# A change to a kernel

A Trainium2 kernel in raw Bass. Each change is traced through the code before it is run; then its result is given, and at the end why.

## The inputs

From the reference program:

~~~python
D_MODEL = 1024
BATCH = 1
SEQ = 256
DEPTH = 2
CHUNK = 64
Q_BLOCK = 128
HEAD_DIM = 64
FOX_HEADS = 6
SB_HEADS = 6
FOX_WIDTH = FOX_HEADS * HEAD_DIM
SB_WIDTH = SB_HEADS * HEAD_DIM
MIX_WIDTH = D_MODEL
SSM_WIDTH = MIX_WIDTH - FOX_WIDTH - SB_WIDTH
SSM_GROUP = 16
SSM_GROUPS = SSM_WIDTH // SSM_GROUP
SSM_STATE = 64
D_FF = 3584
N_EXPERTS = 8
TOP_K = 2
N_DENSE_LAYERS = (DEPTH + 1) // 2
N_MOE_LAYERS = DEPTH // 2
EPS = 1e-6
PROJ_SIZES = (
    FOX_WIDTH, FOX_WIDTH, FOX_WIDTH, FOX_HEADS,
    SB_WIDTH, SB_WIDTH, SB_WIDTH,
    SSM_WIDTH,
)
PROJ_WIDTH = sum(PROJ_SIZES)
PROJ_SPLITS = [int(v) for v in np.cumsum(PROJ_SIZES)[:-1]]
kernel_name = "hybrid_fox_stickbreak_s5_moe_trunk"
~~~

The reference program's inputs, by name, type and shape:

~~~text
x: float32 [1, 256, 1024]
attn_norm: float32 [2, 1024]
ffn_norm: float32 [2, 1024]
w_in: float32 [2, 1024, 2566]
b_forget: float32 [2, 6]
fox_q_norm: float32 [2, 64]
fox_k_norm: float32 [2, 64]
ssm_a_re: float32 [2, 16, 64]
ssm_a_im: float32 [2, 16, 64]
ssm_log_dt: float32 [2, 16]
ssm_b_re: float32 [2, 16, 64, 16]
ssm_b_im: float32 [2, 16, 64, 16]
ssm_c_re: float32 [2, 16, 16, 64]
ssm_c_im: float32 [2, 16, 16, 64]
ssm_d: float32 [2, 256]
ssm_w_glu: float32 [2, 256, 256]
ssm_b_glu: float32 [2, 256]
out_norm: float32 [2, 1024]
w_out: float32 [2, 1024, 1024]
dense_w_gate: float32 [1, 1024, 3584]
dense_w_up: float32 [1, 1024, 3584]
dense_w_down: float32 [1, 3584, 1024]
moe_w_router: float32 [1, 1024, 8]
moe_w_gate: float32 [1, 8, 1024, 3584]
moe_w_up: float32 [1, 8, 1024, 3584]
moe_w_down: float32 [1, 8, 3584, 1024]
~~~

## The kernel

This version passes the check below. Parts that the changes do not touch are left out, as marked.

~~~python
import math
from contextlib import ExitStack
import numpy as np
import concourse.bass as bass
from concourse import mybir
F32 = mybir.dt.float32
F32R = mybir.dt.float32r
I32 = mybir.dt.int32
ALU = mybir.AluOpType
ACT = mybir.ActivationFunctionType
AX = mybir.AxisListType
P = 128
SEQ = 256
D_MODEL = 1024
DEPTH = 2
D_FF = 3584
# ... lines 17 to 19 left out
SSM_WIDTH = 256
EXPERTS = 8
EPS = 1e-6
TILES = SEQ // P
KD = D_MODEL // P
BANK = 512
F_CHUNK = 512
F_CHUNKS = D_FF // F_CHUNK
F_SUBS = F_CHUNK // P
BIG_NEG = -1e30
_E = 3 * HEADS_WIDTH + HEADS
PROJ_WIDTH = _E + 3 * HEADS_WIDTH + SSM_WIDTH
CH_SU = (PROJ_WIDTH - SSM_WIDTH, SSM_WIDTH)
# ... lines 33 to 39 left out
SU, FQ, FK, FVG, SQ, SK, SV = range(7)
# ... lines 41 to 47 left out
U_FFN = U_CHUNK * F_CHUNKS
# ... lines 49 to 57 left out
C_EPS = C_TROW + SEQ
# ... lines 59 to 61 left out
S_GA, S_GF, S_GO = 0, KD, 2 * KD
S_ARE, S_AIM, S_LDT = 3 * KD, 4 * KD, 5 * KD
S_DSK, S_BGL = 6 * KD, 6 * KD + 2
# ... lines 65 to 71 left out
TWO_PI_A = 6.28125
TWO_PI_B = round((TWO_PI - TWO_PI_A) * 2 ** 20) / 2 ** 20
TWO_PI_C = TWO_PI - TWO_PI_A - TWO_PI_B
# ... lines 75 to 80 stand in the diff
OUT_BANKS = (0, 1, 3, 4)
MIX_PARTS = ((2, (0, 1)), (2, (2,)), (6, (3, 4)), (7, (5,)))
ROUND_12 = 1.5 * 2.0 ** 11
MOE_SEMS = ("gate", "up", "silu", "h", "t", "hhi", "hlo", "y", "ysb")
def trunk(nc, x_d, consts_d, small_d, b_d, c_d, wglu_d, w_in_d, w_out_d,
          dg_d, du_d, dd_d, wr_d, mg_d, mu_d, md_d, out_d):
    ctx = ExitStack()
    with ctx:
# ... lines 89 to 109 left out
        x = keep("x", [P, TILES, D_MODEL])
        consts = keep("consts", [P, C_WIDTH])
        small = keep("small", [P, DEPTH, S_WIDTH])
        stat = keep("stat", [P, 64])
# ... lines 114 to 130 left out
        h = keep("h", [P, TILES, D_MODEL])
# ... lines 132 to 135 left out
        su, e = over(at_h, "su", [P, TILES, SSM_WIDTH])
# ... lines 137 to 144 left out
        wglu = keep("wglu", [P, 2, SSM_WIDTH])
# ... lines 146 to 169 left out
        d_sg, e = over(e, "d_sg", [P, F_SUBS, SEQ])
        d_h, e = over(e, "d_h", [P, F_SUBS, SEQ])
        d_hi, e = over(e, "d_hi", [P, 2, F_SUBS, SEQ], F32R)
        d_lo, e = over(e, "d_lo", [P, 2, F_SUBS, SEQ], F32R)
# ... lines 174 to 179 left out
        m_y, e = over(e, "m_y", [P, D_MODEL])
# ... lines 181 to 186 left out
        pb = ctx.enter_context(nc.psum_tensor("pb", [P, 8, BANK], F32))
        x_in, const_in, small_in, bmat_in, cmat_in, wglu_in, wr_in, out_done = map(sem, (
            "x_in", "const_in", "small_in", "bmat_in", "cmat_in", "wglu_in", "wr_in", "out_done"))
# ... lines 190 to 196 stand in the diff
         foxT_ready, fT_copied, logits_ready, fox_max, fox_p, pT_ready, pT_even, pT_odd,
# ... lines 198 to 204 stand in the diff
            "foxT_ready fT_copied logits_ready fox_max fox_p pT_ready pT_even pT_odd "
            "foxy_ready foxy_done z_ready sb_l sp_ready a_ready at_ready sby_ready sby_done "
            "mix_sq mix_sum mix_rstd mix_ready mixT_ready x_done tab_ang tab_sin "
# ... lines 208 to 226 left out
        eps = consts[:, C_EPS:C_EPS + 1]
# ... lines 228 to 233 left out
        def steps(first=False, last=False):
            for c in range(F_CHUNKS):
# ... lines 236 to 239 left out
        def out_done_at(n):
            return 2 * (U_FFN0, U_L1, U_MOE)[n]
# ... lines 242 to 244 left out
        def _(sp):
            def small_loads(layer):
                if layer:
                    sp.wait_ge(x_done, 4)
# ... lines 249 to 265 left out
            def out_loads(layer):
                w = w_out_d[layer].rearrange("(k p) n -> p k n", p=P)
                for j in range(U_OUT):
                    k = OUT_K_ORDER[2 * j]
                    load(u_attn(layer) + U_IN + j, w[:, k:k + 2, :], D_MODEL)
# ... lines 271 to 280 left out
            for layer in range(DEPTH):
                attn_loads(layer)
                out_loads(layer)
                if layer == 0:
                    u = U_FFN0
                    for c in range(F_CHUNKS + 1):
                        if c < F_CHUNKS:
# ... lines 288 to 291 left out
                        if c:
                            for j in range(2):
                                load(u, down_src(dd_d, c - 1, j), D_MODEL)
# ... lines 295 to 297 left out
            def item_loads(u0, slot0, gate, up, down, prev_down):
                j = 0
                for c, before in steps():
# ... lines 301 to 304 left out
                    w, b = (down, before) if c else (prev_down, F_CHUNKS - 1)
                    if w is not None:
                        for i in range(2):
                            load(u0 + j, down_src(w, b, i), D_MODEL, (slot0 + j) % RAW)
# ... lines 309 to 321 left out
            for j in range(2):
                load(last * U_BODY + (U_BODY + U_BASE1 + j), down_src(of(md_d, ex), F_CHUNKS - 1, j), D_MODEL,
# ... lines 324 to 329 left out
        def _(act):
            A = nc.scalar.activation
            n_link = [0]
            def link(ins):
                n_link[0] += 1
                ins.then_inc(act_seq, 1)
                act.wait_ge(act_seq, n_link[0])
            def exp_ln_table():
                nc.scalar.preload_act_table_set("natural_log_exp_and_others")
            def hi(g, n, slot=None, uslot=None, uses=None):
# ... lines 340 to 343 left out
                                16 * (u // RAW + 1) if uses is None else uses)
                if not isinstance(g, int) or g >= RING:
                    act.wait_ge(halves_used, g - RING + 1)
# ... lines 347 to 369 stand in the diff
                    act.wait_ge(tab_ang, 5 * layer + 1)
                    A(s5s[:, 8, :], s5s[:, 6, :], ACT.Sin, scale=TWO_PI * (1 - 2e-7)).then_inc(s5_trig, 1)
                    A(s5s[:, 9, :], s5s[:, 6, :], ACT.Sin, scale=math.pi).then_inc(s5_trig, 1)
                ks = slice(2 * q, 2 * q + 2)
                act.wait_ge(tab_ang, 5 * layer + q + 2)
                link(A(tabc[:, ks], ang[:, ks], ACT.Sin, scale=math.pi))
                A(tabs[:, ks], rnd[:, ks], ACT.Sin, scale=TWO_PI * (1 - 2e-7))
                link(A(tabc[:, ks], tabc[:, ks], ACT.Square))
                A(tabc[:, ks], tabc[:, ks], ACT.Copy, scale=-2.0, bias=1.0).then_inc(tab_ready, 1)
            def s5_exps(layer):
                if layer:
                    act.wait_ge(s5_y, 2 * layer)
                link(A(s5s[:, 0, :], col(layer, S_LDT, KD), ACT.Exp))
                act.wait_ge(act_seq, n_link[0])
                for k in range(KD):
                    last = A(s5s[:, 1, k:k + 1], s5s[:, 0, k:k + 1], ACT.Exp, scale=col(layer, S_ARE + k))
                last.then_inc(s5_exp, 1)
            def attention(layer):
# ... lines 388 to 393 left out
                def square(j, b):
                    act.wait_ge(halves_used, proj_done(L, j))
                    if j == FK:
                        act.wait_ge(qk_sum, 2 * L + 1)
                    A(fsq[:], pb[:, b:b + 2, 0:HEADS_WIDTH], ACT.Square).then_inc(qk_sq, 1)
                def rstd(j):
                    act.wait_ge(qk_sum, 2 * L + j)
                    o = 12 * (j - 1)
                    link(A(stat2[:, 24 + o:36 + o], stat2[:, o:o + 12], ACT.Ln, scale=1.0 / HEAD_DIM, bias=eps))
                    A(stat2[:, o:o + 12], stat2[:, 24 + o:36 + o], ACT.Exp, scale=-0.5).then_inc(qk_rstd, 1)
# ... lines 404 to 410 stand in the diff
                his(FQ, 2, 3)
                if L == 0:
# ... lines 413 to 416 left out
                A(uT[:].rearrange("p m s -> p (m s)"), pb[:, 4, :], ACT.Copy).then_inc(uT_copied, 1)
# ... lines 418 to 424 left out
                rstd(FQ)
# ... lines 426 to 428 left out
                rstd(FK)
                his(SQ, 1, 2, 3)
                act.wait_ge(halves_used, proj_done(L, FVG))
                A(fv[:], pb[:, 2:4, 0:HEADS_WIDTH], ACT.Copy).then_inc(fv_copied, 1)
# ... lines 433 to 435 left out
                link(A(gatel[:], gatel[:], ACT.Exp, scale=-1.0))
                A(gatel[:], gatel[:], ACT.Ln, bias=1.0).then_inc(gate_l, 1)
                his(SK, 2, 3)
                act.wait_ge(halves_used, proj_done(L, SQ))
                A(sqT[:, 0:2, :], pb[:, 0:2, 0:SEQ], ACT.Copy, scale=HEAD_DIM ** -0.5).then_inc(sq_copied, 1)
                A(sqT[:, 2, :], pb[:, 4, 0:SEQ], ACT.Copy, scale=HEAD_DIM ** -0.5).then_inc(sq_copied, 1)
                his(SV)
                act.wait_ge(halves_used, proj_done(L, SK))
                A(skT[:, 0:2, :], pb[:, 2:4, 0:SEQ], ACT.Copy).then_inc(sk_copied, 1)
                A(skT[:, 2, :], pb[:, 4, 0:SEQ], ACT.Copy).then_inc(sk_copied, 1)
                hi(g0 + 2 * U_IN, D_MODEL)
                hi(g0 + 2 * U_IN + 1, D_MODEL)
                act.wait_ge(halves_used, proj_done(L, SV))
                A(sv[:], pb[:, 0:2, 0:HEADS_WIDTH], ACT.Copy).then_inc(sv_copied, 1)
                act.wait_ge(s5_y, 2 * L + 2)
                A(s5g[:], s5y[:], ACT.Gelu_apprx_tanh).then_inc(s5_gelu, 1)
                hi(g0 + 2 * U_IN + 2, D_MODEL)
                act.wait_ge(glu_ready, L + 1)
                for m in range(2):
                    A(s5sg[:, m, :], pb[:, 2, m * SEQ:(m + 1) * SEQ], ACT.Sigmoid,
                      bias=col(L, S_BGL + m)).then_inc(glu_sig, 1)
                exp_ln_table()
                def sb_softplus(b):
# ... lines 459 to 462 left out
                    link(A(sb_u[:], sb_u[:], ACT.Exp, scale=-1.0))
                    A(sb_u[:], sb_u[:], ACT.Ln, bias=1.0).then_inc(sb_l, 1)
                def sb_weights(b):
# ... lines 466 to 468 left out
                    A(sb_a[:], pb[:, 5:8, 0:3 * P], ACT.Exp).then_inc(at_ready, 1)
                def fox_probs(grp):
                    act.wait_ge(fox_max, 3 * L + grp + 1)
                    for j in range(2):
                        hd = 2 * grp + j
                        bank = FOX_BANKS[grp] + j
                        for t in range(TILES):
                            o, n = (0, P) if t == 0 else (P, 2 * P)
                            last = A(pf[:, hd, o:o + n], pb[:, bank, o:o + n], ACT.Exp,
                                     bias=fox_nmax[:, grp, t, j:j + 1], accum_out=fox_rs[:, t, hd:hd + 1])
                    last.then_inc(fox_p, 1)
                def pT_copy(hd):
                    act.wait_ge(pT_ready, HEADS * L + hd + 1)
                    A(pT[:, hd, :], pb[:, 3, 0:3 * P], ACT.Copy).then_inc(pT_even, 1)
                def mix_rms(m):
                    act.wait_ge(foxy_done if m == 0 else sby_done, (L + 1) * (m + 1))
                    w = HEADS_WIDTH
                    A(sqtmp[:, :, m * w:(m + 1) * w], ymix[:, :, m * w:(m + 1) * w], ACT.Square).then_inc(mix_sq, 1)
                    act.wait_ge(mix_sum, 2 * L + m + 1)
                    o = 12 * m
                    link(A(stat2[:, 24 + o:36 + o], stat2[:, o:o + 12], ACT.Ln, scale=1.0 / HEAD_DIM, bias=eps))
                    A(stat2[:, o:o + 12], stat2[:, 24 + o:36 + o], ACT.Exp, scale=-0.5).then_inc(mix_rstd, 1)
                def mix_his(part):
                    act.wait_ge(mixT_ready, 4 * L + part + 1)
                    for i, k in enumerate(MIX_PARTS[part][1]):
                        A(act_hi[:, k, :], pb[:, MIX_PARTS[part][0], i * SEQ:(i + 1) * SEQ], ACT.Copy,
                          scale=col(L, S_GO + k)).then_inc(mix_hi, 1)
# ... lines 496 to 500 left out
                A(s5q[:], s5y[:], ACT.Square).then_inc(s5_sq, 1)
# ... lines 502 to 505 left out
                link(A(s5m[:].rearrange("p m s -> p (m s)"), pb[:, 2, :], ACT.Ln, bias=eps))
                A(s5m[:], s5m[:], ACT.Exp, scale=-0.5).then_inc(s5_rstd, 1)
# ... lines 508 to 510 left out
                for m in range(2):
                    A(act_hi[:, 6 + m, :], s5q[:, m, :], ACT.Copy, scale=col(L, S_GO + 6 + m)).then_inc(mix_hi, 1)
                hi(g0 + 2 * U_IN + 3, D_MODEL)
# ... lines 514 to 516 left out
                hi(g0 + 2 * U_IN + 4, D_MODEL)
                mix_his(1)
                hi(g0 + 2 * U_IN + 5, D_MODEL)
                mix_rms(1)
                mix_his(2)
                mix_his(3)
# ... lines 523 to 539 stand in the diff
                            trig(1, j // 2)
                if c:
                    for j in range(4):
                        hi(g, HALF)
                        g += 1
                if c < F_CHUNKS:
                    act.wait_ge(halves_used, ffn_done(2 * U_FFN0, c, 1, True))
# ... lines 547 to 551 left out
                if c < F_CHUNKS:
                    act.wait_ge(d_hf, c + 1)
                    if c >= 2:
# ... lines 555 to 564 stand in the diff
            nc.scalar.preload_act_table(ACT.Silu)
            def item(i, first):
                j = [0]
# ... lines 568 to 579 left out
                def xg_hi_split(after):
                    act.wait_ge(m_staged, after)
                    A(xg_hi[:], stage[:], ACT.Copy).then_inc(m_xghi, 1)
                if first:
                    xg_hi_split(2)
                for c, before in steps():
                    q = i * F_CHUNKS + c
                    his(4)
                    if c == 1 and not first:
                        act.wait_ge(halves_used, ffn_done(g0, 0, 2, False))
                        A(m_y[:], pb[:, 4:6, :], ACT.Copy).then_inc(m_ysb, 1)
                    his(4)
                    if c or not first:
                        act.wait_ge(m_T, q)
                        A(m_hi[:, before % 2 if c else 0], pb[:, 6, :], ACT.Copy).then_inc(m_hhi, 1)
                    if c == 5:
                        act.wait_ge(m_gtT, i + 1)
                        A(m_gt[:].rearrange("p t s -> p (t s)"), pb[:, 7, 0:2 * P], ACT.Copy).then_inc(m_gtc, 1)
                    act.wait_ge(halves_used, ffn_done(g0, c, 0, first))
# ... lines 599 to 603 left out
                act.wait_ge(halves_used, ffn_done(g0, F_CHUNKS - 1, 1, first))
# ... lines 605 to 610 left out
            act.wait_ge(m_T, last * F_CHUNKS + F_CHUNKS)
            A(m_hi[:, 0], pb[:, 6, :], ACT.Copy).then_inc(m_hhi, 1)
# ... lines 613 to 616 left out
            act.wait_ge(halves_used, last * H_BODY + (H_BODY + st + 4))
            A(m_y[:], pb[:, 4:6, :], ACT.Copy).then_inc(m_ysb, 1)
        @block.vector
        def _(dve):
            V = nc.vector
            n_link = [0]
            def link(ins):
                n_link[0] += 1
                ins.then_inc(dve_seq, 1)
                dve.wait_ge(dve_seq, n_link[0])
            def lo(g, n, slot=None, uslot=None):
                slot = g % RING if slot is None else slot
                r = g // 2 % RAW if uslot is None else uslot
                part = slot % 2
# ... lines 631 to 645 stand in the diff
                th, n, phi, phi_hi, phi_lo = (s5s[:, i, :] for i in (2, 3, 6, 4, 5))
                k, part = divmod(step - 1, 3)
                ks = slice(2 * k, 2 * k + 2)
                if step == 0:
                    dve.wait_ge(s5_exp, layer + 1)
                    link(V.tensor_tensor(th, s5s[:, 0, :], col(layer, S_AIM, KD), ALU.mult))
                    link(V.tensor_scalar(n, th, 1.0 / TWO_PI, ROUND_ONE, ALU.mult, ALU.add))
                    link(V.tensor_scalar(n, n, ROUND_ONE, None, ALU.subtract))
                    for two_pi in (TWO_PI_A, TWO_PI_B, TWO_PI_C):
                        link(V.scalar_tensor_tensor(th, n, -two_pi, th, ALU.mult, ALU.add))
                    link(V.tensor_scalar(phi, th, 1.0 / TWO_PI, None, ALU.mult))
                    link(V.tensor_scalar(phi, phi, 0.5, -0.5, ALU.min, ALU.max))
                    link(V.tensor_scalar(phi_hi, phi, ROUND_12, ROUND_12, ALU.add, ALU.subtract))
                    V.tensor_tensor(phi_lo, phi, phi_hi, ALU.subtract).then_inc(tab_ang, 1)
                    dve.wait_ge(tab_ang, 5 * layer + 1)
                elif part == 0:
# ... lines 662 to 664 left out
                    link(V.tensor_scalar(rnd[:, ks], ang[:, ks], ROUND_ONE, ROUND_ONE, ALU.add, ALU.subtract))
                elif part == 1:
                    link(V.tensor_tensor(ang[:, ks], ang[:, ks], rnd[:, ks], ALU.subtract))
                    for kk in (2 * k, 2 * k + 1):
                        last = V.scalar_tensor_tensor(ang[:, kk, :], trow, phi_lo[:, kk:kk + 1], ang[:, kk, :],
                                                      ALU.mult, ALU.add)
                    link(last)
                else:
                    link(V.tensor_scalar(rnd[:, ks], ang[:, ks], ROUND_ONE, ROUND_ONE, ALU.add, ALU.subtract))
                    V.tensor_tensor(rnd[:, ks], ang[:, ks], rnd[:, ks], ALU.subtract).then_inc(tab_ang, 1)
            def coefs(layer):
# ... lines 676 to 680 left out
                link(V.tensor_scalar(cs, cs, -2.0, 1.0, ALU.mult, ALU.add))
                link(V.tensor_tensor(nr, mag, cs, ALU.mult))
                link(V.tensor_scalar(nr, nr, -1.0, None, ALU.add))
# ... lines 684 to 686 left out
                link(V.tensor_tensor(den, den, t1, ALU.add))
# ... lines 688 to 690 left out
                link(V.tensor_tensor(cr, cr, t1, ALU.add))
# ... lines 692 to 706 left out
                link(V.tensor_tensor(cbar[:, 2], cbar[:, 2], cmat[:, 1], ALU.add))
# ... lines 708 to 740 left out
            def attention(layer):
# ... lines 742 to 746 left out
                def qk_sums(j):
                    dve.wait_ge(qk_sq, 2 * L + j)
                    o = 12 * (j - 1)
                    V.tensor_reduce(stat2[:, o:o + 12], fsq[:].rearrange("p t (h d) -> p (t h) d", d=HEAD_DIM),
                                    AX.X, ALU.add).then_inc(qk_sum, 1)
                def qk_norm(j, b):
                    dve.wait_ge(qk_rstd, 2 * L + j)
# ... lines 754 to 762 left out
                for chunk in range(len(CHUNKS)):
                    q = chunk - (S5_CHUNK0, S5_CHUNK1)[L]
                    for j in range(4):
# ... lines 766 to 785 left out
                        if (chunk, j) == (SQ, 3):
                            dve.wait_ge(fv_copied, L + 1)
                            bf = col(L, S_BF, HEADS).unsqueeze(1).broadcast_to([P, TILES, HEADS])
                            V.tensor_tensor(gatez[:], pb[:, 2:4, HEADS_WIDTH:HEADS_WIDTH + HEADS], bf,
                                            ALU.add).then_inc(gate_read, 1)
# ... lines 791 to 803 left out
                for m in range(2):
                    if m == 0:
                        dve.wait_ge(s5_used, 4 * L + 4)
                    V.scalar_tensor_tensor(s5y[:, m, :], uT[:, m, :], col(L, S_DSK + m),
                                           pb[:, 7, m * SEQ:(m + 1) * SEQ], ALU.mult, ALU.add).then_inc(s5_y, 1)
# ... lines 809 to 814 left out
                def sb_plus(b):
# ... lines 816 to 818 left out
                    V.scalar_tensor_tensor(sb_sp[:], pb[:, 5:8, 0:3 * P], 0.0, sb_u[:], ALU.max,
                                           ALU.add).then_inc(sp_ready, 1)
# ... lines 821 to 835 left out
                def mix_sums(m):
                    dve.wait_ge(mix_sq, 2 * L + m + 1)
                    for t in range(TILES):
                        o = 12 * m + 6 * t
                        last = V.tensor_reduce(
                            stat2[:, o:o + 6],
                            sqtmp[:, t, m * HEADS_WIDTH:(m + 1) * HEADS_WIDTH].rearrange("p (h d) -> p h d", d=HEAD_DIM),
                            AX.X, ALU.add)
# ... lines 844 to 858 left out
                lo(g0 + 2 * U_IN + 1, D_MODEL)
# ... lines 860 to 862 left out
                lo(g0 + 2 * U_IN + 2, D_MODEL)
# ... lines 864 to 888 left out
                lo(g0 + 2 * U_IN + 3, D_MODEL)
# ... lines 890 to 892 left out
                lo(g0 + 2 * U_IN + 4, D_MODEL)
                sby_copy(1)
                mix_sums(1)
                lo(g0 + 2 * U_IN + 5, D_MODEL)
                mix_scale(1)
                mix_los(2)
# ... lines 899 to 923 stand in the diff
                            tables(1, 8 * (c - 3) + j)
                        if c == 6 and j == 1:
                            coefs(1)
# ... lines 927 to 930 left out
                if c < F_CHUNKS:
                    dve.wait_ge(d_silu, c + 1)
                    if c:
                        dve.wait_ge(d_hlo, c)
                    V.tensor_tensor(d_h[:], d_sg[:], pb[:, 0:4, SEQ:2 * SEQ], ALU.mult).then_inc(d_hf, 1)
# ... lines 936 to 947 stand in the diff
            revb = rev.unsqueeze(1).broadcast_to(shape)
            def bc(a):
# ... lines 950 to 959 left out
            link(V.scalar_tensor_tensor(lg2, sel1, -3e38, lg, ALU.mult, ALU.add))
            argmax(lg2, stat2[:, 2:4], sel2)
            V.tensor_tensor(sel, sel1, sel2, ALU.add).then_inc(r_sel, 1)
            V.tensor_tensor(stat2[:, 6:8], stat2[:, 2:4], stat2[:, 0:2], ALU.subtract).then_inc(r_d, 1)
            dve.wait_ge(r_e, 1)
            link(V.tensor_scalar(stat2[:, 10:12], stat2[:, 8:10], 1.0, None, ALU.add))
# ... lines 966 to 969 left out
            link(V.tensor_tensor(gates, gates, e8, ALU.add))
            dve.wait_ge(r_cnt, 1)
            link(V.scalar_tensor_tensor(posm, sel, -1e6,
                                        pb[:, 7, 0:2 * EXPERTS].rearrange("p (t e) -> p t e", t=TILES),
                                        ALU.mult, ALU.add))
            link(V.tensor_scalar(posm, posm, 1e6 - 1.0, None, ALU.add))
            ovr, inc, oh = (R[:, 9, 0, 0:EXPERTS], R[:, 9, 1, 0:EXPERTS], R[:, 10, 0, 0:EXPERTS])
            link(V.tensor_scalar(ovr, pb[:, 7, 2 * EXPERTS:3 * EXPERTS], float(CAP), None, ALU.is_gt))
            link(V.tensor_tensor_scan(inc, ones[:, 0:EXPERTS], ovr, 0.0, ALU.mult, ALU.add))
# ... lines 979 to 981 left out
            link(V.tensor_scalar(ef[:, ITEMS_MAX:ITEMS_MAX + 1], inc[:, EXPERTS - 1:EXPERTS],
                                 float(EXPERTS - 1), None, ALU.add))
            link(V.tensor_copy(pos_i[:, :, 0:EXPERTS], posm))
            link(V.tensor_copy(gate_i[:, :, 0:EXPERTS], gates))
            for j in range(ITEMS_MAX - EXPERTS):
# ... lines 987 to 990 left out
                link(V.tensor_reduce(stat2[:, 14:16], e8, AX.X, ALU.add))
                link(V.tensor_scalar(pos_i[:, :, it], stat2[:, 14:16], -float(CAP), None, ALU.add))
                link(V.tensor_tensor(e8, gates, ohb, ALU.mult))
                link(V.tensor_reduce(gate_i[:, :, it], e8, AX.X, ALU.add))
                link(V.tensor_tensor(w8[:, 0, :], oh, eidx, ALU.mult))
                link(V.tensor_reduce(ef[:, it:it + 1], w8[:, 0, :], AX.X, ALU.add))
# ... lines 997 to 1001 left out
            def stage_half(k, event):
                dve.wait_ge(m_gather, event)
# ... lines 1004 to 1006 left out
            def xg_lo_split(event):
                dve.wait_ge(m_xghi, event)
                V.tensor_tensor(xg_lo[:], stage[:], xg_hi[:].bitcast(F32), ALU.subtract).then_inc(m_xglo, 1)
            def add_piece(p, event):
                t, nh = p // 2, p % 2
                dve.wait_ge(m_scat, event)
                xs = x[:, t, nh * BANK:(nh + 1) * BANK]
                V.tensor_tensor(xs, xs, pb[:, 7, :], ALU.add).then_inc(m_added, 1)
# ... lines 1015 to 1018 left out
            def item(i, first):
# ... lines 1020 to 1027 left out
                for c, before in steps():
                    q = i * F_CHUNKS + c
# ... lines 1030 to 1050 left out
                    dve.wait_ge(halves_used, ffn_done(g0, c, 1, first))
# ... lines 1052 to 1059 left out
            dve.wait_ge(m_hhi, last * F_CHUNKS + F_CHUNKS)
# ... lines 1061 to 1068 left out
        def _(pe):
            M = nc.tensor.matmul
            def T(out, in_, n=P):
                return nc.tensor.transpose(out, in_, ident)
# ... lines 1073 to 1076 left out
                return M(out, ll, rh, start=False, stop=stop)
            def wpair(slot, a, b):
                return whi[:, slot, a:b], wlo[:, slot, a:b]
# ... lines 1080 to 1093 stand in the diff
                def middle(chunk):
                    if chunk == FQ:
                        for m in range(2):
                            for t in range(TILES):
                                last = T(pb[:, 4, m * SEQ + t * P:m * SEQ + (t + 1) * P],
                                         su[:, t, m * P:(m + 1) * P])
# ... lines 1100 to 1103 left out
                def project(chunk, banks):
                    n = CHUNKS[chunk][1]
                    for j in range(4):
                        if j == 2:
                            middle(chunk)
                        g = g0 + 4 * chunk + j
                        pe.wait_ge(lo_ready, g + 1)
                        for t in range(TILES):
                            for kk in range(2):
                                k = 2 * j + kk
                                if chunk == 0 and t == 0:
                                    pe.wait_ge(hT_lo, 8 * (2 * L) + k + 1)
                                last = three(pb[:, banks[t], 0:n], apair(k, t * P, (t + 1) * P),
                                             wpair(g % RING, kk * n, (kk + 1) * n), k == 0, k == KD - 1)
                        last.then_inc(halves_used, 1)
                def project_T(chunk, banks):
                    n = CHUNKS[chunk][1]
                    for j in range(4):
# ... lines 1122 to 1125 left out
                        for pr in range(3):
                            for kk in range(2):
                                k = 2 * j + kk
                                last = three(pb[:, banks[pr], 0:SEQ],
                                             wpair(g % RING, kk * n + pr * P, kk * n + (pr + 1) * P),
                                             apair(k, 0, SEQ), k == 0, k == KD - 1)
                        last.then_inc(halves_used, 1)
# ... lines 1133 to 1156 left out
                                     w[:, kk, :], start=(n == 0), stop=(n == 3))
                    last.then_inc(s5_used, 1)
                def before(chunk):
# ... lines 1160 to 1166 stand in the diff
                project(FK, (0, 1))
                before(FVG)
                pe.wait_ge(qk_normed, 2 * L + 1)
                project(FVG, (2, 3))
# ... lines 1171 to 1179 left out
                project(SV, (0, 1))
# ... lines 1181 to 1199 left out
                def sb_sums(b):
                    pe.wait_ge(sp_ready, 2 * L + b + 1)
                    for j in range(3):
                        bank = 5 + j
                        M(pb[:, bank, 0:2 * P], nrev, sb_sp[:, j, 0:2 * P], start=False, stop=False,
                          skip_group_check=True)
                        M(pb[:, bank, P:2 * P], nones, sb_sp[:, j, 2 * P:3 * P], start=False, stop=False,
                          skip_group_check=True)
                        last = M(pb[:, bank, 2 * P:3 * P], nrev, sb_sp[:, j, 2 * P:3 * P], start=False, stop=True,
                                 skip_group_check=True)
                    last.then_inc(a_ready, 1)
                def sb_values(b):
                    bank = SBY_BANKS[b]
                    for j in range(3):
                        hd = 3 * b + j
                        c0, o = hd * HEAD_DIM, j * HEAD_DIM
                        M(pb[:, bank, o:o + HEAD_DIM], sb_a[:, j, 0:P], sv[:, 0, c0:c0 + HEAD_DIM],
                          start=True, stop=True)
                        M(pb[:, bank, SBW + o:SBW + o + HEAD_DIM], sb_a[:, j, P:2 * P], sv[:, 0, c0:c0 + HEAD_DIM],
                          start=True, stop=False)
                        last = M(pb[:, bank, SBW + o:SBW + o + HEAD_DIM], sb_a[:, j, 2 * P:3 * P],
                                 sv[:, 1, c0:c0 + HEAD_DIM], start=False, stop=True)
                    last.then_inc(sby_ready, 1)
                def fox_logits(grp):
                    for j in range(2):
                        hd = 2 * grp + j
                        bank = FOX_BANKS[grp] + j
                        pe.wait_ge(fT_copied, HEADS * L + (HEADS if grp else hd + 1))
                        for t in range(TILES):
                            o, n = (0, P) if t == 0 else (P, 2 * P)
                            M(pb[:, bank, o:o + n], fT[:, hd, t * P:(t + 1) * P], fT[:, HEADS + hd, 0:n],
                              start=True, stop=False)
                            last = M(pb[:, bank, o + n - P:o + n], ident, fmask, start=False, stop=True)
                    last.then_inc(logits_ready, 1)
                def prob_transposes(hd):
                    if hd >= 2:
                        pe.wait_ge((pT_even, pT_odd)[hd % 2], 3 * L + hd // 2)
                    for blk_ in range(3):
                        last = T(pb[:, 3 + hd % 2, blk_ * P:(blk_ + 1) * P], pf[:, hd, blk_ * P:(blk_ + 1) * P])
                    last.then_inc(pT_ready, 1)
                def mix_transposes(part):
                    bank, ks = MIX_PARTS[part]
                    for i, k in enumerate(ks):
                        for t in range(TILES):
                            last = T(pb[:, bank, i * SEQ + t * P:i * SEQ + (t + 1) * P], ymix[:, t, k * P:(k + 1) * P])
                    last.then_inc(mixT_ready, 1)
                def out_project(j):
                    k = OUT_K_ORDER[j]
                    g = g0 + 2 * U_IN + j
                    pe.wait_ge(lo_ready, g + 1)
                    pe.wait_ge(mix_lo, 8 * L + j + 1)
                    for t in range(TILES):
# ... lines 1252 to 1257 stand in the diff
                pe.wait_ge(aug_ready, L + 1)
                for hd in range(HEADS):
                    if hd >= 2:
                        pe.wait_ge(fT_copied, HEADS * L + hd - 1)
                    for j in range(2):
                        for t in range(TILES):
                            o = j * SEQ + t * P
                            last = T(pb[0:AUG, 3 + hd % 2, o:o + P], qk[:, t, j * HEADS + hd, :])
# ... lines 1266 to 1325 left out
            pe.wait_ge(hT_lo, 2 * KD)
            g = 2 * U_FFN0
            for c in range(F_CHUNKS + 1):
                if c < F_CHUNKS:
                    for part in range(2):
                        for j in range(4):
# ... lines 1332 to 1334 left out
                            for s in range(F_SUBS):
# ... lines 1336 to 1340 left out
                            last.then_inc(halves_used, 1)
                            g += 1
                if c:
                    b = (c - 1) % 2
                    pe.wait_ge(d_hlo, c)
                    for j in range(F_SUBS):
                        pe.wait_ge(lo_ready, g + 1)
                        for t in range(TILES):
                            for nh in range(2):
                                last = three(pb[:, 4 + 2 * t + nh, :],
# ... lines 1351 to 1356 stand in the diff
            attention(1)
            transposes(3)
            pe.wait_ge(wr_in, 16)
            pe.wait_ge(hT_hi, 8 * 4)
# ... lines 1361 to 1382 left out
            def scatter_piece(p):
                t, nh = p // 2, p % 2
                M(pb[:, 7, :], m_gt[:, t, :], m_y[:, nh * BANK:(nh + 1) * BANK],
                  start=True, stop=True).then_inc(m_scat, 1)
            def h_transposes(count):
                pe.wait_ge(m_hf, count)
                for s in range(F_SUBS):
                    last = T(pb[:, 6, s * P:(s + 1) * P], m_h[:, s * P:(s + 1) * P])
                last.then_inc(m_T, 1)
            def down(b, j, slot, start, stop):
                for nh in range(2):
                    last = three(pb[:, 4 + nh, :], (m_hi[:, b, j * P:(j + 1) * P], m_lo[:, b, j * P:(j + 1) * P]),
                                 wpair(slot, nh * BANK, (nh + 1) * BANK), start, stop)
# ... lines 1396 to 1399 left out
            def item(i, first):
# ... lines 1401 to 1408 left out
                def gate_or_up(bank):
                    for j in range(4):
                        slot = half()
                        for kk in range(2):
                            k = 2 * j + kk
                            last = three(pb[:, bank, :], (xg_hi[:, k, :], xg_lo[:, k, :]),
                                         wpair(slot, kk * F_CHUNK, (kk + 1) * F_CHUNK), k == 0, k == KD - 1)
                        last.then_inc(halves_used, 1)
                for c, before in steps():
                    q = i * F_CHUNKS + c
# ... lines 1419 to 1441 left out
                    if c or not first:
# ... lines 1443 to 1446 left out
                        for j in range(F_SUBS):
                            slot = half()
                            last = down(b, j, slot, cc == 0 and j == 0, cc == F_CHUNKS - 1 and j == F_SUBS - 1)
                            last.then_inc(halves_used, 1)
# ... lines 1451 to 1465 left out
            pe.wait_ge(m_hlo, last * F_CHUNKS + (F_CHUNKS - 1))
            h_transposes(last * F_CHUNKS + F_CHUNKS)
            pe.wait_ge(m_hlo, last * F_CHUNKS + F_CHUNKS)
            st = 2 * U_BASE1
            for j in range(4):
                pe.wait_ge(lo_ready, last * H_BODY + (H_BODY + st + j + 1))
                done = down(0, j, (st + j) % RING, False, j == 3)
                done.then_inc(halves_used, 1)
# ... lines 1474 to 1552 left out
~~~

## The check

Each version is built for the chip and then run in the instruction-level simulator with its race detector on. The run must end, and the outputs must be finite and agree with the reference within bounds. A version can fail by a data race, a semaphore race, a deadlock, NaN or inf, wrong values, a read of memory that it has not written, or a refusal by the build. The simulator fills memory that was never written with NaN and refuses most reads of bytes that still belong to an earlier tile.

## Change 1, to the kernel above

~~~diff
--- before.py
+++ after.py
@@ -75,6 +75,7 @@
 ROUND_ONE = 12582912.0
 TABLE_STEPS = 13
 S5_CHUNK0, S5_CHUNK1 = FVG, FK
+XT_BANKS = ((0, 1, 2, 3), (2, 5, 6, 7))
 FOX_BANKS = (0, 3, 0)
 SBW = HEADS_WIDTH // 2
 SBY_BANKS = (2, 5)
@@ -190,7 +191,7 @@
         raw_in = [sem(f"raw_in{i}") for i in range(RAW)]
         hi_ready, lo_ready, halves_used = sem("hi_ready"), sem("lo_ready"), sem("halves_used")
         dve_seq, act_seq = sem("dve_seq"), sem("act_seq")
-        (x_ss, normed, xT_ready, hT_hi, hT_lo, su_copied, qk_sq, qk_sum, qk_rstd,
+        (out_tile0, x_sq, x_sum, x_rstd, normed, xT_ready, hT_hi, hT_lo, su_copied, qk_sq, qk_sum, qk_rstd,
          qk_normed, fv_copied, gate_read, gate_l, logf_ready, sq_copied, sk_copied, sv_copied,
          uT_ready, uT_copied, bu_first, bu_ready, bu_read, s5_prod, s5_used, s5_y, s5_gelu, glu_ready,
          glu_sig, s5_r, s5_sq, s5_ms, s5_rstd, s5_norm, mix_hi, mix_lo, c_ready, aug_ready,
@@ -198,7 +199,7 @@
          foxy_ready, foxy_done, z_ready, sb_l, sp_ready, a_ready, at_ready, sby_ready, sby_done,
          mix_sq, mix_sum, mix_rstd, mix_ready, mixT_ready, x_done, tab_ang, tab_sin,
          tab_ready, s5_exp, s5_trig, cbar_ready) = map(sem, (
-            "x_ss normed xT_ready hT_hi hT_lo su_copied qk_sq qk_sum qk_rstd "
+            "out_tile0 x_sq x_sum x_rstd normed xT_ready hT_hi hT_lo su_copied qk_sq qk_sum qk_rstd "
             "qk_normed fv_copied gate_read gate_l logf_ready sq_copied sk_copied sv_copied "
             "uT_ready uT_copied bu_first bu_ready bu_read s5_prod s5_used s5_y s5_gelu glu_ready "
             "glu_sig s5_r s5_sq s5_ms s5_rstd s5_norm mix_hi mix_lo c_ready aug_ready "
@@ -347,23 +348,32 @@
                 r = u % RAW if uslot is None else uslot
                 part = slot % 2
                 A(whi[:, slot, 0:n], raw[:, r, part * n:part * n + n], ACT.Copy).then_inc(hi_ready, 1)
-            def norm_stats(event, count):
+            def norm_stats(event):
+                def squares(t):
+                    for nh in range(2):
+                        if event:
+                            act.wait_ge(x_done, 4 * (event - 1) + 2 * t + nh + 1)
+                        last = A(h[:, t, nh * BANK:(nh + 1) * BANK], x[:, t, nh * BANK:(nh + 1) * BANK],
+                                 ACT.Square, accum_out=stat[:, 2 * t + nh:2 * t + nh + 1])
+                    last.then_inc(x_sq, 1)
+                def rstd(t):
+                    act.wait_ge(x_sum, 2 * event + t + 1)
+                    link(A(stat[:, 6 + t:7 + t], stat[:, 4 + t:5 + t], ACT.Ln, scale=1.0 / D_MODEL, bias=eps))
+                    A(stat[:, 8 + t:9 + t], stat[:, 6 + t:7 + t], ACT.Exp, scale=-0.5).then_inc(x_rstd, 1)
                 if event == 0:
                     act.wait_ge(x_in, 16)
                     act.wait_ge(const_in, 16)
-                else:
-                    act.wait_ge(x_done, 4 * event)
-                for t in range(TILES):
-                    link(A(h[:, t, :], x[:, t, :], ACT.Square, accum_out=stat[:, t:t + 1]))
-                link(A(stat[:, 2:4], stat[:, 0:2], ACT.Ln, scale=1.0 / D_MODEL, bias=eps))
-                A(stat[:, 4:6], stat[:, 2:4], ACT.Exp, scale=-0.5).then_inc(x_ss, 1)
+                squares(0)
+                rstd(0)
+                squares(1)
+                rstd(1)
             def hT_his(event, layer, gain):
-                bank0 = 0 if event % 2 else 4
+                banks = XT_BANKS[event % 2]
                 for k in range(KD):
                     if k % 2 == 0:
                         act.wait_ge(xT_ready, 4 * event + k // 2 + 1)
                     dst = hT_f if event == 3 else act_hi
-                    b, o = bank0 + k // 2, (k % 2) * SEQ
+                    b, o = banks[k // 2], (k % 2) * SEQ
                     A(dst[:, k, :], pb[:, b, o:o + SEQ], ACT.Copy, scale=col(layer, gain + k)).then_inc(hT_hi, 1)
             def trig(layer, q):
                 if q == 0:
@@ -404,7 +414,7 @@
                 his(SU)
                 his(FQ, 0)
                 act.wait_ge(halves_used, proj_done(L, SU))
-                A(su[:], pb[:, 0:2, 0:SSM_WIDTH], ACT.Copy).then_inc(su_copied, 1)
+                A(su[:], pb[:, 4:6, 0:SSM_WIDTH], ACT.Copy).then_inc(su_copied, 1)
                 his(FQ, 1)
                 if L == 0:
                     trig(0, 0)
@@ -523,17 +533,17 @@
                 for j in range(6, 8):
                     hi(g0 + 2 * U_IN + j, D_MODEL)
             exp_ln_table()
-            norm_stats(0, 0)
+            norm_stats(0)
             act.wait_ge(small_in, 16)
             s5_exps(0)
             hT_his(0, 0, S_GA)
             attention(0)
-            norm_stats(1, 0)
+            norm_stats(1)
             hT_his(1, 0, S_GF)
             g = 2 * U_FFN0
             for c in range(F_CHUNKS + 1):
                 if c < F_CHUNKS:
-                    for j in range(8):
+                    for j in range(0 if c != 1 else 3, 8 if c else 11):
                         hi(g, HALF)
                         g += 1
                         if c == 5 and j % 2:
@@ -555,10 +565,10 @@
                         act.wait_ge(halves_used, ffn_done(2 * U_FFN0, c - 1, 2, True))
                     A(d_hi[:, c % 2], d_h[:], ACT.Copy).then_inc(d_hhi, 1)
             exp_ln_table()
-            norm_stats(2, 0)
+            norm_stats(2)
             hT_his(2, 1, S_GA)
             attention(1)
-            norm_stats(3, 0)
+            norm_stats(3)
             hT_his(3, 1, S_GF)
             act.wait_ge(r_d, 1)
             A(stat2[:, 8:10], stat2[:, 6:8], ACT.Exp).then_inc(r_e, 1)
@@ -631,15 +641,19 @@
                 dve.wait_ge(hi_ready, g + 1)
                 V.tensor_tensor(wlo[:, slot, 0:n], raw[:, r, part * n:part * n + n],
                                 whi[:, slot, 0:n].bitcast(F32), ALU.subtract).then_inc(lo_ready, 1)
-            def norm(event):
-                dve.wait_ge(x_ss, event + 1)
-                for t in range(TILES):
-                    V.tensor_scalar(h[:, t, :], x[:, t, :], stat[:, 4 + t:5 + t], None, ALU.mult).then_inc(normed, 1)
+            def norm_step(event, t, scale):
+                if scale:
+                    dve.wait_ge(x_rstd, 2 * event + t + 1)
+                    V.tensor_scalar(h[:, t, :], x[:, t, :], stat[:, 8 + t:9 + t], None, ALU.mult).then_inc(normed, 1)
+                else:
+                    dve.wait_ge(x_sq, 2 * event + t + 1)
+                    V.tensor_tensor(stat[:, 4 + t:5 + t], stat[:, 2 * t:2 * t + 1], stat[:, 2 * t + 1:2 * t + 2],
+                                    ALU.add).then_inc(x_sum, 1)
             def hT_los(event, layer, gain):
-                bank0 = 0 if event % 2 else 4
+                banks = XT_BANKS[event % 2]
                 for k in range(KD):
                     dve.wait_ge(hT_hi, 8 * event + (k | 1) + 1)
-                    b, o = bank0 + k // 2, (k % 2) * SEQ
+                    b, o = banks[k // 2], (k % 2) * SEQ
                     V.scalar_tensor_tensor(act_lo[:, k, :], pb[:, b, o:o + SEQ], col(layer, gain + k),
                                            act_hi[:, k, :].bitcast(F32), ALU.mult, ALU.subtract).then_inc(hT_lo, 1)
             def tables(layer, step):
@@ -899,25 +913,37 @@
                 mix_los(3)
                 for j in range(6, 8):
                     lo(g0 + 2 * U_IN + j, D_MODEL)
-            def residual(n):
-                dve.wait_ge(halves_used, out_done_at(n))
-                for t in range(TILES):
-                    for nh in range(2):
-                        xs = x[:, t, nh * BANK:(nh + 1) * BANK]
-                        bank = 4 + 2 * t + nh if n == 1 else OUT_BANKS[2 * t + nh]
-                        V.tensor_tensor(xs, xs, pb[:, bank, :], ALU.add).then_inc(x_done, 1)
+            def residual_and_norm(n):
+                def add(t, nh):
+                    if nh == 0:
+                        if t == 0:
+                            dve.wait_ge(out_tile0, n + 1)
+                        else:
+                            dve.wait_ge(halves_used, out_done_at(n))
+                    xs = x[:, t, nh * BANK:(nh + 1) * BANK]
+                    bank = 4 + 2 * t + nh if n == 1 else OUT_BANKS[2 * t + nh]
+                    V.tensor_tensor(xs, xs, pb[:, bank, :], ALU.add).then_inc(x_done, 1)
+                add(0, 0)
+                add(0, 1)
+                norm_step(n + 1, 0, False)
+                add(1, 0)
+                norm_step(n + 1, 0, True)
+                add(1, 1)
+                norm_step(n + 1, 1, False)
+                norm_step(n + 1, 1, True)
             dve.wait_ge(const_in, 16)
             dve.wait_ge(small_in, 16)
-            norm(0)
+            for t in range(TILES):
+                norm_step(0, t, False)
+                norm_step(0, t, True)
             hT_los(0, 0, S_GA)
             attention(0)
-            residual(0)
-            norm(1)
+            residual_and_norm(0)
             hT_los(1, 0, S_GF)
             g = 2 * U_FFN0
             for c in range(F_CHUNKS + 1):
                 if c < F_CHUNKS:
-                    for j in range(8):
+                    for j in range(0 if c != 1 else 3, 8 if c else 11):
                         lo(g, HALF)
                         g += 1
                         if c in (3, 4) and 8 * (c - 3) + j < TABLE_STEPS:
@@ -936,12 +962,10 @@
                     dve.wait_ge(d_hhi, c + 1)
                     V.tensor_tensor(d_lo[:, c % 2], d_h[:], d_hi[:, c % 2].bitcast(F32),
                                     ALU.subtract).then_inc(d_hlo, 1)
-            residual(1)
-            norm(2)
+            residual_and_norm(1)
             hT_los(2, 1, S_GA)
             attention(1)
-            residual(2)
-            norm(3)
+            residual_and_norm(2)
             R = smalls_r
             lg, lg2, e8, w8, sel1, sel2, sel, gates, posm = (R[:, i, :, 0:EXPERTS] for i in range(9))
             shape = [P, TILES, EXPERTS]
@@ -1080,14 +1104,14 @@
             def apair(k, a, b):
                 return act_hi[:, k, a:b], act_lo[:, k, a:b]
             def transposes(event):
-                bank0 = 0 if event % 2 else 4
-                pe.wait_ge(normed, 2 * event + 2)
-                for k in range(KD):
-                    for t in range(TILES):
-                        last = T(pb[:, bank0 + k // 2, (k % 2) * SEQ + t * P:(k % 2) * SEQ + (t + 1) * P],
+                banks = XT_BANKS[event % 2]
+                for t in range(TILES):
+                    pe.wait_ge(normed, 2 * event + t + 1)
+                    for k in range(KD):
+                        last = T(pb[:, banks[k // 2], (k % 2) * SEQ + t * P:(k % 2) * SEQ + (t + 1) * P],
                                  h[:, t, k * P:(k + 1) * P])
-                    if k % 2:
-                        last.then_inc(xT_ready, 1)
+                        if k % 2 and t:
+                            last.then_inc(xT_ready, 1)
             def attention(layer):
                 L = layer
                 g0 = 2 * u_attn(L)
@@ -1160,7 +1184,7 @@
                     q = chunk - (S5_CHUNK0, S5_CHUNK1)[L]
                     if 0 <= q <= 3:
                         bu(q)
-                project(SU, (0, 1))
+                project(SU, (4, 5))
                 pe.wait_ge(su_copied, L + 1)
                 project(FQ, (2, 3))
                 before(FK)
@@ -1252,6 +1276,8 @@
                         for nh in range(2):
                             last = three(pb[:, OUT_BANKS[2 * t + nh], :], apair(k, t * P, (t + 1) * P),
                                          wpair(g % RING, nh * BANK, (nh + 1) * BANK), j == 0, j == KD - 1)
+                        if j == KD - 1 and t == 0:
+                            last.then_inc(out_tile0, 1)
                     last.then_inc(halves_used, 1)
                 pe.wait_ge(s5_y, 2 * L + 2)
                 sb_logits(0)
@@ -1351,6 +1377,8 @@
                                              (d_hi[:, b, j, t * P:(t + 1) * P], d_lo[:, b, j, t * P:(t + 1) * P]),
                                              wpair(g % RING, nh * BANK, (nh + 1) * BANK),
                                              c == 1 and j == 0, c == F_CHUNKS and j == F_SUBS - 1)
+                            if c == F_CHUNKS and j == F_SUBS - 1 and t == 0:
+                                last.then_inc(out_tile0, 1)
                         last.then_inc(halves_used, 1)
                         g += 1
             transposes(2)
~~~

### Trace

1. Hunks in order.
 - `XT_BANKS` added: even events use PSUM banks 0-3, odd events use 2, 5, 6, 7 (before: even 4-7, odd 0-3).
 - Semaphores: `x_ss` removed; `out_tile0`, `x_sq`, `x_sum`, `x_rstd` added, in the same order in tuple and string (net three more).
 - `norm_stats`: per tile, squares in two halves with accumulators `stat[:, 0:4]`, sum 4:6, Ln 6:8, Exp 8:10.
 - `hT_his`, `hT_los`, `transposes`: new banks. `transposes` loops `t` outside.
 - `su` copy and `project(SU)`: banks 4, 5 instead of 0, 1.
 - FFN split loops on ACT and DVE: c=0 takes j 0..10, c=1 takes 3..7.
 - DVE `norm_step`, `residual_and_norm` replace `norm`, `residual`.
 - `out_tile0` incremented in `out_project` and in the dense down loop.

2. Stat handshake, event 0. ACT: `squares(0)` gives x_sq=1, then `act.wait_ge(x_sum, 1)`. DVE: `wait_ge(x_sq, 1)`, adds columns 0 and 1 into 4, x_sum=1, then waits x_rstd 1. ACT does Ln (linked) and Exp, x_rstd=1. Tile 1 repeats with 2, using columns 2, 3, 5, 7, 9. Event 3 ends at x_sq = x_sum = x_rstd = 8, matching 2*3+1+1. No cycle. The nh=0 accumulator is covered by the increment on the nh=1 square: the Trainium skill's PSUM page calls the ScalarE queue strict FIFO, and the engine-attached update fires on completion.

3. Does the scale read x on the same engine without a wait? The skill's VectorE page warns that DVE program order does not protect a read after write. The scale for tile 0 follows `dve.wait_ge(x_rstd, ...)`. ACT reached that only after `act.wait_ge(x_done, 4*(event-1)+2*t+nh+1)` for both halves: event 1 tile 0 waits 1 and 2, tile 1 waits 3 and 4. So both adds had completed. The same chain orders ACT's square dump into `h[:, t]` before DVE's scale into `h[:, t]`.

4. Can `residual_and_norm` lock up? DVE order for n=0: add(0,0), add(0,1) after out_tile0 >= 1; then x_sq >= 3, which ACT can supply with x_done=2. Next add(1,0) waits `out_done_at(0)`, which PE reaches with no further wait inside its t=1 matmuls. The scale then waits x_rstd 3, already reachable. After add(1,1), x_done=4 frees `squares(1)`, giving x_sq=4, x_sum=4, x_rstd=4. ACT's last `hi` calls of `attention` and DVE's last `lo` calls precede these, so PE is fed. Closed.

5. `out_tile0` counts. In `out_project` the condition is j==KD-1 and t==0: one per layer. In the down loop it is c==7, j==3, t==0: one. The sequence is 1 (attention 0), 2 (FFN), 3 (attention 1), and DVE waits n+1 = 1, 2, 3. The instruction is different from the t=1 one that increments `halves_used`. All from PE in program order, so no semaphore race.

6. PSUM overlap of DVE add and PE. For n=0 and n=2, tile 0 is in banks 0, 1 while PE writes 3, 4 for t=1. For n=1, tile 0 is in 4, 5 while PE writes 6, 7. After `normed` for tile 0, PE transposes while DVE does add(1,1). For n=0/2 that add reads bank 4 and transposes write 2, 5, 6, 7. For n=1 the add reads 7 and transposes write 0-3. add(1,0), which reads bank 3 or 6, precedes the scale on the DVE FIFO. No shared bank.

7. Earlier readers of the new transpose banks. Odd event: bank 2 held mix parts 0 and 1, 6 part 2, 7 part 3; `out_project` waits `mix_lo` up to 8L+8, and the lows follow the highs. Bank 5 held SB values, copied by `sby_copy(1)` before `mix_sums(1)` on DVE. Even event 2: banks 0-3 held gate/up; DVE's `d_h` multiply reads them after `d_silu`, and PE waits `d_hlo` 7 before the last down step. Clean.

8. Users after the transposes. Layer 0: SU goes to 4, 5, and each k waits `hT_lo` k+1 at t=0, so all eight are drained before FQ writes 2, 3 and FK writes 0, 1. `hT_los` waits `hT_hi` first, so ACT's reads are done too. Layer 1: SU writes 4, 5 after hT_lo 17, which follows every residual read of 4-7. `middle(FQ)` writes uT to bank 4: is the SU copy finished? `pe.wait_ge(su_copied, L+1)` stands before `project(FQ)`. Event 1: FFN gate/up writes 0-3 after `hT_lo` 16, and down writes 4-7 later. Event 3: PE waits `hT_hi` 32 before the router.

9. Transpose loop. For t=0, k=0..7 fill the left half of each SEQ column group; for t=1 the right halves. `xT_ready` rises only at t=1 and odd k: four per event, as `4 * event + k // 2 + 1` expects. When bank `banks[0]` is released, PE moves to `banks[1]` and never returns. A t=1 transpose clears bits over the bank, not data, per the skill's PSUM page, so t=0 data stays and nothing accumulates.

10. FFN prefetch. c=0 handles g offsets 0..10, c=1 handles 3..7, meaning offsets 11..15: 11 + 5 = 16, and `g` continues in order. ACT offset 10 waits halves_used for offset 10-RING. With RING of 3 it needs offset 7, the last c=0 half, which needs no SiLU; larger rings need less. With RING of 2 it would need offset 8, possibly behind SiLU. The constant is in a left-out line, but 11 = 8+3 fits a ring of at least 3. The raw loads keep u order in SP, and their slot waits are left out. The side work (`c in (3, 4)`, `c == 5`, `c == 6`) does not meet c 0 or 1.

11. Earlier write of h[:, 0]. ACT now squares while PE finishes t=1. For events 1 and 3 PE still reads `act_hi`, `act_lo` and weights. `act_hi` is written while the transposes of later k still read h, so it cannot share h; `act_lo` is written next to it, after the final transposes of each pair, with the same requirement. For event 2 PE still reads `d_hi[:, 0]`, `d_lo[:, 0]`. Would these lie on h? h takes 2*1024*4 = 8192 bytes; `d_sg` and `d_h` take 4096 each before `d_hi`. If the chain begins at h, `d_hi` starts exactly at its end; a start beyond h is also clear. The base is left out. `d_sg` and `d_h` were last read before d_hlo 7, so they are safe.

12. Stat columns 6:10 are new uses; `stat` is 64 wide, and no printed line uses those columns otherwise. Aliases in left-out lines stay unseen. The [P,1] add has legal fp32 SBUF operands in one tensor, same partitions. Reuse across events is ordered by `x_done`, which DVE raises after its previous reads.

13. Weighing: no printed line gives a fault. The riskiest new access is ACT's square into `h[:, 0]` of event 2 while PE still reads `d_hi`/`d_lo`; the sizes of `d_sg` plus `d_h` equal h, which closes it for a chain starting at or past h. Next is the prefetch depth against RING. The forecast is a pass.

Verdict before the run: it passes the check (chance of passing: 83 in 100).

### Result

The version passed the check.

## Why change 1 passed

A near version failed with a data race:

~~~text
PsumBankConflict: PSUM bank conflict (core 0): PE WRITE(pb) and the earlier DVE READ(pb) both use PSUM bank 7, partitions 0-31, and nothing orders them: the earlier instruction is DVE instruction #422 and engine PE is only synchronized with DVE instructions through #421.
Prior Instruction I-3284 : DVE TensorTensor out=[dt.float32@x_52_set+1536:[[2048, 128], [1, 512]]] in=[dt.float32@x_52_set+1536:[[2048, 128], [1, 512]], dt.float32@pb_set+3584:[[4096, 128], [1, 512]]] op=AluOpType.add  update:S[x_done]++1
[cut]
~~~

From that version to this one:

~~~diff
--- before.py
+++ after.py
@@ -76,4 +76,5 @@
 TABLE_STEPS = 13
 S5_CHUNK0, S5_CHUNK1 = FVG, FK
+XT_BANKS = ((0, 1, 2, 3), (2, 5, 6, 7))
 FOX_BANKS = (0, 3, 0)
 SBW = HEADS_WIDTH // 2
@@ -368,10 +369,10 @@
                 rstd(1)
             def hT_his(event, layer, gain):
-                bank0 = 0 if event % 2 else 4
+                banks = XT_BANKS[event % 2]
                 for k in range(KD):
                     if k % 2 == 0:
                         act.wait_ge(xT_ready, 4 * event + k // 2 + 1)
                     dst = hT_f if event == 3 else act_hi
-                    b, o = bank0 + k // 2, (k % 2) * SEQ
+                    b, o = banks[k // 2], (k % 2) * SEQ
                     A(dst[:, k, :], pb[:, b, o:o + SEQ], ACT.Copy, scale=col(layer, gain + k)).then_inc(hT_hi, 1)
             def trig(layer, q):
@@ -414,5 +415,5 @@
                 his(FQ, 0)
                 act.wait_ge(halves_used, proj_done(L, SU))
-                A(su[:], pb[:, 0:2, 0:SSM_WIDTH], ACT.Copy).then_inc(su_copied, 1)
+                A(su[:], pb[:, 4:6, 0:SSM_WIDTH], ACT.Copy).then_inc(su_copied, 1)
                 his(FQ, 1)
                 if L == 0:
@@ -650,8 +651,8 @@
                                     ALU.add).then_inc(x_sum, 1)
             def hT_los(event, layer, gain):
-                bank0 = 0 if event % 2 else 4
+                banks = XT_BANKS[event % 2]
                 for k in range(KD):
                     dve.wait_ge(hT_hi, 8 * event + (k | 1) + 1)
-                    b, o = bank0 + k // 2, (k % 2) * SEQ
+                    b, o = banks[k // 2], (k % 2) * SEQ
                     V.scalar_tensor_tensor(act_lo[:, k, :], pb[:, b, o:o + SEQ], col(layer, gain + k),
                                            act_hi[:, k, :].bitcast(F32), ALU.mult, ALU.subtract).then_inc(hT_lo, 1)
@@ -1104,9 +1105,9 @@
                 return act_hi[:, k, a:b], act_lo[:, k, a:b]
             def transposes(event):
-                bank0 = 0 if event % 2 else 4
+                banks = XT_BANKS[event % 2]
                 for t in range(TILES):
                     pe.wait_ge(normed, 2 * event + t + 1)
                     for k in range(KD):
-                        last = T(pb[:, bank0 + k // 2, (k % 2) * SEQ + t * P:(k % 2) * SEQ + (t + 1) * P],
+                        last = T(pb[:, banks[k // 2], (k % 2) * SEQ + t * P:(k % 2) * SEQ + (t + 1) * P],
                                  h[:, t, k * P:(k + 1) * P])
                         if k % 2 and t:
@@ -1184,5 +1185,5 @@
                     if 0 <= q <= 3:
                         bu(q)
-                project(SU, (0, 1))
+                project(SU, (4, 5))
                 pe.wait_ge(su_copied, L + 1)
                 project(FQ, (2, 3))
~~~

The riskiest access is PE's early transpose of tile 0 while DVE still adds tile 1. In `residual_and_norm`, the tile-0 scale raises `normed` before `add(1, 1)`. For n=1 that add reads bank 4+2+1 = 7, and `transposes(2)` waits only for `normed` 5.

The near version had `bank0 = 0 if event % 2 else 4`, so event 2 transposed tile 0 into banks 4 to 7. Its message shows this pair: DVE #422 adds x+1536 (t=1, nh=1) with pb+3584, which is bank 7, and PE is synchronized only through #421. In the printed order, #421 is the tile-0 scale.

`XT_BANKS` now gives even events 0 to 3, clear of bank 7. Odd events get 2, 5, 6, 7, clear of bank 4, which the n=0 and n=2 adds read.

Even transposes in 0 to 3 would meet SU's old banks 0, 1. `project(SU, (4, 5))` and the matching `su` copy avoid that (that mix was not run).

The rule, an ordered access per PSUM bank and quadrant between engines, is in the message and the Trainium skill's PSUM page.

On a chip. No chip run of this version is shown, and a pass in the simulator leaves that open.

The trace in hindsight. The forecast was right. Step 6 decided it: it pairs the last add, bank 4 or 7, with the early transposes in 2, 5, 6, 7 or 0 to 3, which is exactly the pair of the near run. Step 8 closed the SU move for `hT_lo`. Steps 7, 10, 11 and 12 leaned on left-out lines: the mix lows, the value of `RING`, the base of the overlay chain, and possible aliases of `stat`. The pass settles for the simulator that the prefetch of 11 halves does not lock up and that the early square into `h[:, 0]` meets no live reader.

To carry over. When a per-tile handoff lets PE start before DVE has evacuated the last tile, list the banks that the remaining DVE reads use and check them against PE's new writes for each event parity. Then check the next user of the banks the writes moved to.
